# A change to a kernel

A Trainium2 kernel in Tile. Each change is traced through the code before it is run; then its result is given, and at the end why.

## The inputs

From the reference program:

~~~python
D_MODEL = 1024
BATCH = 1
SEQ = 256
DEPTH = 1
HEAD_DIM = 64
GDN_HEADS = 6
GDN_CONV = 4
GDN_CHUNK = 64
GDN_WIDTH = GDN_HEADS * HEAD_DIM
NSA_HEADS = 6
NSA_KV_HEADS = 2
NSA_GROUP = NSA_HEADS // NSA_KV_HEADS
NSA_WIDTH = NSA_HEADS * HEAD_DIM
NSA_KV_WIDTH = NSA_KV_HEADS * HEAD_DIM
CMP_LEN = 32
CMP_STRIDE = 16
CMP_HIDDEN = 256
SEL_BLOCK = 64
SEL_TOPK = 16
WINDOW = 512
Q_BLOCK = 128
FORCED_SCORE = 1e4
POOL_WINDOWS = (2, 4, 8, 16)
POOL_GROUP_DIM = 64
POOL_WIDTH = 4 * POOL_GROUP_DIM
D_MIX = GDN_WIDTH + NSA_WIDTH + POOL_WIDTH
IN_SPLITS = (3 * GDN_WIDTH, GDN_WIDTH, GDN_HEADS, GDN_HEADS, NSA_WIDTH, 6 * NSA_KV_WIDTH, 3 * NSA_HEADS, POOL_WIDTH)
D_IN = 3 * GDN_WIDTH + GDN_WIDTH + GDN_HEADS + GDN_HEADS + NSA_WIDTH + 6 * NSA_KV_WIDTH + 3 * NSA_HEADS + POOL_WIDTH
D_FF = 4 * D_MODEL
EPS = 1e-6
CHUNK = 64
FOX_HEADS = 8
FOX_HEAD_DIM = 64
FOX_WIDTH = FOX_HEADS * FOX_HEAD_DIM
DIFF_HEADS = 4
DIFF_HEAD_DIM = 64
DIFF_V_DIM = 2 * DIFF_HEAD_DIM
def setup_inputs(seed=0):
    out = dict(first_inputs(seed))
    for name, value in second_inputs(seed + 1).items():
        if name != "x":
            out[name + "_2"] = value
    return out
def setup_inputs(seed=0):
    import zlib
    import numpy as np
    out = dict(_drawn_inputs(seed))
    spreads = {}
    factors = {'norm_mix': 2.941,
     'gdn_norm': 5.953,
     'nsa_q_norm': 8.0,
     'nsa_k_norm': 8.0,
     'g_mix_2': 4.197,
     'lam_q1_2': 8.0,
     'lam_k1_2': 6.343,
     'lam_q2_2': 3.446,
     'lam_k2_2': 2.944,
     'g_subln_2': 4.478,
     'g_moe_2': 5.411,
     'b_group_2': 4.885,
     'b_expert_2': 6.787,
     'g_final_2': 5.639}
    for name, (base, spread) in spreads.items():
        noise = np.random.default_rng([zlib.crc32(name.encode()), seed]).standard_normal(out[name].shape)
        drawn = base * np.exp(spread * noise) if base else spread * noise
        out[name] = __import__('jax').numpy.asarray(drawn.astype(out[name].dtype))
    for name, factor in factors.items():
        out[name] = (out[name] * factor).astype(out[name].dtype)
    return out
~~~

## The kernel

This version passes the check below. Parts that the changes do not touch are left out, as marked.

~~~python
import math
from contextlib import ExitStack, contextmanager
import numpy as np
import concourse.bass as bass
import concourse.tile as tile
from concourse import mybir
from concourse._compat import with_exitstack
F32 = mybir.dt.float32
F32R = mybir.dt.float32r
BF16 = mybir.dt.bfloat16
I32 = mybir.dt.int32
AF = mybir.ActivationFunctionType
OP = mybir.AluOpType
AX = mybir.AxisListType
PSUM = bass.MemoryType.PSUM
P = 128
T = 256
D = 1024
NEG = -1e30
EPS = 1e-6
RING = 6
SPL = dict(k="g", nq="p", ks=None, v="a", q="g", kc=None, u="g", z=None)
BK = dict(k="acc", v="acc", q="acc", nq="acc", ks="mg", kc="acc", u="mn", z="acc", a0="mn", a1="acc", a2="mn", a3="acc", a4="mn", a5="acc")
ORDER1 = ("nq k k gates k k nq gates k nq low v nq nq ks ks ks nq low kc ks ks low ks np v np v np v v v dbl "
          "dbl a4 q a0 dbl a4 q prep a4 q dbl q q dbl kc low dbl kc prep kc dbl dbl sol sol kc sol a0 sol q "
          "sco sol a1 sco sco a1 u kc rec z a2 cmp u u rec a1 a0 u u a2 a3 rec rec u a3 cmp rec a5 a2 y pm cmp "
          "rec z z a5 prep z a3 z z cmp pm fin rec a5 no fin o pm fin no")
SPL2 = dict(fq="p", fk="a", fv="g", dq="g", dk=None, dv=None, g0="g", g1="a", g2="g", g3="a", pa="a", pb=None, o0=None, o1=None, o2=None)
BK2 = dict(fq="acc", fk="acc", fv="acc", dq="acc", dk="acc", dv="acc", g0="acc", g1="acc", g2="acc", g3="acc")
ORDER2 = ("fk x x fq fk fk fk fk lam fq fq fv fq fq fq x fg fg fk fv fv fv fv fv dk f1 f1 dk f2 f1 f2 f1 dq f0 "
          "f0 f0 dk f2 f0 f3 f0 f2 f3 f2 f3 f1 dk dk dq dq dq dq f3 dv dq dk dv dv dv g0 dv d3 f3 d0 d0 g0 g0 "
          "g0 g0 pa d1 g1 dv g2 d1 d1 d1 d2 d3 d2 d0 d2 d2 d3 d0 d3 g1 g1 g1 g1 sn sn g1 g2 g0 pb g2 g2 g3 g2 "
          "g3 g3 g2 g3 g3 wo wo m0 m0 m0 m0 m0 m1 m1 m1 m1 g3 out m1")
S1 = 5
SLOTS = "wxyz01234dcbarrrrrrfegh"
AHEAD = 13
BGT = 1
OUT = ((0, 4), (4, 6), (6, 8))
NPAIR = 16
POOL_W = (2, 4, 8, 16)
def _pack(items, dtype=np.float64):
    off, arrs, o = {}, [], 0
    for name, a in items:
        a = np.asarray(a, dtype).reshape(P, -1)
        off[name] = (o, a.shape[1])
        arrs.append(a)
        o += a.shape[1]
    return off, np.concatenate(arrs, axis=1)
def _const_arrays():
    p = np.arange(P)[:, None]
    j = np.arange(P)[None, :]
    j64 = np.arange(64)[None, :]
    same = (p // 64) == (j // 64)
    z = [("idn", p == j), ("ONE", np.ones((P, P)))]
    f = [("TI", same & (p <= j)),
# ... lines 56 to 63 left out
    f.append(("QM4", (i // 16 % 2 == 1) & (r // 16 == i // 16 - 1)))
    f.append(("QM5", np.broadcast_to(r < 32, (P, 32))))
    k = np.arange(T)[None, :]
    f.append(("RCNT", np.concatenate(
        [1.0 / np.minimum(k + 1.0, np.where(p < 64, POOL_W[2 * a], POOL_W[2 * a + 1])) for a in range(2)], 1)))
    d = [("UT", p <= k),
# ... lines 70 to 74 left out
    u = [("SUX", (p <= j) - 256.0 * (p == j)), ("ONEX", np.ones((P, P)))]
# ... lines 76 to 78 left out
    f.append(("CMP01", cv))
    b = [("idb", p == j),
         ("CM", np.where(j <= p, 0.0, NEG)),
# ... lines 82 to 84 left out
    b.append(("SLI", np.concatenate([(p == j) * 2.0 ** (-2.0 * h) for h in range(1, 5)], 1)))
    for tt in range(2):
        q = tt * 128 + p
        kk = np.arange(128 * (tt + 1))[None, :]
        b.append((f"DIST{tt}", np.where(kk // 64 <= q // 64, -np.abs(q - kk), NEG)))
# ... lines 90 to 136 left out
def run(steps):
    for _ in steps:
        pass
@with_exitstack
def fused_kernel(ctx, tc, I, out, dbg=None):
    nc = tc.nc
    V, S, G, PE = nc.vector, nc.scalar, nc.gpsimd, nc.tensor
    dump = dbg if dbg is not None else (lambda n, ap: None)
    cst = ctx.enter_context(tc.tile_pool(name="cst", bufs=1))
    ring = ctx.enter_context(tc.tile_pool(name="ring", bufs=RING, reuse_waits="tile"))
    tail = ctx.enter_context(ExitStack())
    early = ctx.enter_context(ExitStack())
    cs1 = early.enter_context(tc.tile_pool(name="cs1", bufs=1, side="right", reuse_waits="tile"))
    cs2 = tail.enter_context(tc.tile_pool(name="cs2", bufs=1, reuse_waits="tile"))
    dr = ctx.enter_context(tc.tile_pool(name="dr", bufs=1, space=bass.MemoryType.DRAM))
    ps = []
    @contextmanager
    def banks(name, **n):
        with tc.tile_pool(name=name, bufs=1, space=PSUM, reuse_waits="tile") as p_:
            ps.append((p_, n))
# ... lines 157 to 164 left out
    acc, mx, mg, mn = psum("acc"), psum("mx"), psum("mg"), psum("mn")
# ... lines 166 to 172 left out
    p1 = cs1.tile([P, off[0, "n"]], F32, name="p1")
# ... lines 174 to 176 left out
    S.dma_start(p1, I["p1"])
# ... lines 178 to 183 left out
    p2 = cs1.tile([P, off[1, "n"]], F32, name="p2")
    p4 = cs2.tile([P, off[3, "n"]], F32, name="p4")
    def late_inputs():
        nc.sync.dma_start(cf, I["cf"])
        nc.sync.dma_start(cb, I["cb"])
        nc.sync.dma_start(p2, I["p2"])
# ... lines 190 to 196 left out
        K.cm = cs3.tile([P, _CM.shape[1]], F32, name="cm")
        K.p3 = cs3.tile([P, off[2, "n"]], F32, name="p3")
        nc.sync.dma_start(K.cm, I["cm"])
        nc.sync.dma_start(K.p3, I["p3"])
        K.one = cs3.tile([P, 1], BF16, name="one")
        V.memset(K.one, 1.0)
    def C(name):
        for d, t in ((_C0_OFF, c0), (_CM_OFF, K.cm), (_CF_OFF, cf), (_CD_OFF, cd), (_CU_OFF, cu)):
            if name in d:
                o, n = d[name]
                return t[:, o:o + n]
    def CB(name):
        o, n = _CB_OFF[name]
        return cb[:, o:o + n]
    def PR(name):
        for i, t in enumerate((p1, p2, K.p3, p4, p5)):
# ... lines 213 to 215 left out
    K = Ctx()
    K.cm = K.p3 = None
    idn, idb = C("idn"), CB("idb")
# ... lines 219 to 234 left out
    def split(w32, pool, eng=None, tag="w"):
# ... lines 236 to 242 left out
        else:
            S.activation(hi, w32, AF.Copy)
        (G if eng == "p" else V).tensor_tensor(lo, w32, hi.bitcast(F32), op=OP.subtract)
        return hi, lo
    def mm3(o, a, b, start, stop):
        PE.matmul(o, a[0], b[0], start=start, stop=False)
        PE.matmul(o, a[0], b[1], start=False, stop=False)
        PE.matmul(o, a[1], b[0], start=False, stop=stop)
    def rsqrt_(pool, y, m, scale, eps, tag):
# ... lines 252 to 255 left out
        G.tensor_tensor(y, m, mhalf[:m.shape[0]].to_broadcast(list(m.shape)), op=OP.pow)
    class Rows:
        def __init__(self, src, gain, name, tiles, bank=mn):
# ... lines 259 to 261 left out
        def turn(self, n):
            for c in range(4 * n, 4 * n + 4):
                if c % 2 == 0:
                    pt = self.bank((P, 2, 2, P), name="ptx")
                    for k in range(2):
                        for t in range(2):
                            PE.transpose(pt[:, k, t], self.src[:, t, (c + k) * P:(c + k) * P + P], idn)
                pv = pt[:, c % 2].rearrange("p a b -> p (a b)")
                hi, lo = self.hi[:, c], self.lo[:, c]
                if self.gain is None:
                    S.activation(hi, pv, AF.Copy)
                    V.tensor_tensor(lo, pv, hi.bitcast(F32), op=OP.subtract)
                else:
                    S.activation(hi, pv, AF.Copy, scale=self.gain[:, c:c + 1])
                    V.scalar_tensor_tensor(lo, pv, self.gain[:, c:c + 1], hi.bitcast(F32),
                                           op0=OP.mult, op1=OP.subtract)
# ... lines 278 to 281 left out
        def rms(self):
            q = s8.tile([P, 2], F32, name="ssum", bufs=2)
            V.tensor_reduce(q, self.ss, axis=AX.X, op=OP.add)
# ... lines 285 to 292 left out
    def lin_few(xT, w, n, pool, evac, tag="rtt"):
        wh, wl = split(w, pool, "a", tag="few")
        o = mg((n, T), name="acc_few")
        for k in range(8):
            ks = slice(k * n, k * n + n)
            mmc(o, (wh[:, ks], wl[:, ks]), (xT[0][:, k], xT[1][:, k]), k == 0, k == 7)
        a = pool.tile([n, T], F32, tag=tag, name="rtt")
        S.activation(a, o, AF.Copy)
        pt = mg((P, 2, n), name="prtt")
        for t in range(2):
            PE.transpose(pt[:, t], a[:, t * P:t * P + P], idn[:n, :n])
            evac(t, pt[:, t])
    def lin_tok(xT, wv, n, pool, evac, tsel=None, nk=8, order=None, eng=None, acc=acc):
        hi, lo = xT[0], xT[1]
        sel = tsel or (lambda t: slice(t * P, t * P + P))
        o = [acc(name="acc_t") for t in range(2)]
        for i, k in enumerate(order or range(nk)):
            wk_ = split(wv[k], pool, eng)
            for t in range(2):
                mm3(o[t][:, :n], (hi[:, k, sel(t)], lo[:, k, sel(t)]), wk_, i == 0, i == nk - 1)
# ... lines 313 to 316 left out
    def lin_chan(xT, wv, cols, pool, evac, eng=None, bank=acc):
        hi, lo = xT[0], xT[1]
        nb = len(cols)
        o = [bank((P, 2, T), name="acc_c") for _ in range((nb + 1) // 2)]
# ... lines 321 to 329 left out
    def mmc(o, a, b, start, stop):
        PE.matmul(o, a[0], b[0], start=start, stop=False, skip_group_check=True)
        PE.matmul(o, a[0], b[1], start=False, stop=False, skip_group_check=True)
        PE.matmul(o, a[1], b[0], start=False, stop=stop, skip_group_check=True)
    K.__dict__.update({k: v for k, v in locals().items() if k != "K"})
    K.right = ctx.enter_context(ExitStack())
    with ExitStack() as st:
        K.rp = st.enter_context(tc.tile_pool(name="rt", bufs=1, reuse_waits="tile"))
        s8 = st.enter_context(tc.tile_pool(name="s8", bufs=1, reuse_waits="tile"))
        K.sp = st.enter_context(tc.tile_pool(name="sp", bufs=1, reuse_waits="tile"))
        K.s8 = s8
        K.s8a = lambda dt, name: s8.tile([P, 8, T], dt, name=name, tag="s8", bufs=2)
        K.st8 = st.enter_context(ExitStack())
# ... lines 343 to 352 left out
        K.y = [[yp.tile([P, 512], F32, name=f"y{t}{n}") for n in range(2)] for t in range(2)]
# ... lines 354 to 358 left out
def block1(K):
    nc, tc, I = K.nc, K.tc, K.I
    V, S, G, PE = K.V, K.S, K.G, K.PE
    C, CB, PR, idn, idb, mg, acc, dump = K.C, K.CB, K.PR, K.idn, K.idb, K.mg, K.acc, K.dump
# ... lines 363 to 484 left out
def ffn(K):
    nc, tc, I = K.nc, K.tc, K.I
    V, S, G, PE = K.V, K.S, K.G, K.PE
    xt = K.xt
    with ExitStack() as st:
# ... lines 490 to 494 left out
        V.tensor_tensor(r2, r, r, op=OP.mult)
# ... lines 496 to 509 left out
        for j in range(8):
# ... lines 511 to 513 left out
            hh = wk.tile([P, 4, T], F32R, name="hh", bufs=2)
# ... lines 515 to 524 left out
        _, hh, hl, W2 = last
        K.x2 = K.Rows(xt, K.PR("g_mix2"), "xT2", (K.s8a, K.s8a), K.mg)
# ... lines 527 to 536 left out
def pool_mix(K, wk, uT, yT):
    V, S, G, PE, C, PR, mn = K.V, K.S, K.G, K.PE, K.C, K.PR, K.mn
# ... lines 539 to 544 left out
        s = [wk.tile([P, T], F32, name=f"ps{a}{i}", tag="s1", bufs=S1) for i in range(2)]
# ... lines 546 to 558 left out
        py = mn((P, T), name="pyc")
# ... lines 560 to 566 left out
class Nsa:
    def __init__(self, K, wk):
        self.K, self.wk = K, wk
    def prep(self, gat):
        K, wk, nq, ksw = self.K, self.wk, self.nq, self.ksw
        V, S, G, PE = K.V, K.S, K.G, K.PE
        C, CB, PR, idn, idb, mn, dump = K.C, K.CB, K.PR, K.idn, K.idb, K.mn, K.dump
        I = K.I
# ... lines 575 to 580 left out
        V.tensor_reduce(ss, sq, axis=AX.X, op=OP.add)
# ... lines 582 to 587 left out
        qT = t3("qT", (P, 3, T), "q")
# ... lines 589 to 606 left out
        kT = t3("kT", (P, 2, T), "k")
# ... lines 608 to 614 left out
        S.activation(sg, gat, AF.Exp, scale=-1.0)
        V.tensor_scalar(sg, sg, 1.0, None, op0=OP.add)
        V.reciprocal(sg, sg)
        sg = sg.rearrange("p t (h b) -> p t h b", b=3)
        self.qT, self.kT, self.sg = qT, kT, sg
        self.oT = t3("oT", (P, 3, T), "b")
    def attn(self, n, mn):
        K, wk = self.K, self.wk
        qT, kT, ksw, sg, oT = self.qT, self.kT, self.ksw, self.sg, self.oT
        V, S, G, PE = K.V, K.S, K.G, K.PE
        CB, idn, idb = K.CB, K.idn, K.idb
        t, g = divmod(n, 3)
        nk = P * (t + 1)
        sc, pr, PT = [], [], []
        sm = wk.tile([P, 2, 2], F32, name="sm", bufs=2)
# ... lines 630 to 636 left out
        for k in range(2):
            nm = wk.tile([P, 2], F32, name="nm", bufs=4)
            V.tensor_reduce(nm, sc[k], axis=AX.X, op=OP.max, negate=True)
            pr.append(wk.tile([P, 2, T], F32, name="pr", bufs=4))
# ... lines 641 to 645 left out
        for k in range(2):
# ... lines 647 to 649 left out
            ptr = mn((P, 2, t + 1, P), name="ptr")
# ... lines 651 to 653 left out
            PT.append(wk.tile([P, 2, 2, P], F32, name="PT", bufs=3))
# ... lines 655 to 659 left out
        po = mn((P, P), name="po")
# ... lines 661 to 669 left out
    def compress(self, rbc):
        K, wk, kvc = self.K, self.wk, self.kvc
        V, S, G, PE = K.V, K.S, K.G, K.PE
        C, CB, PR, idn, idb, mn, dump = K.C, K.CB, K.PR, K.idn, K.idb, K.mn, K.dump
        I = K.I
# ... lines 675 to 721 left out
        S.activation(kcs, pkc, AF.Square, accum_out=kss)
# ... lines 723 to 739 left out
    def out(self, yT):
        K, wk = self.K, self.wk
        oT, qT, sg, kcT, vcr = self.oT, self.qT, self.sg, self.kcT, self.vcr
        V, S, G, PE = K.V, K.S, K.G, K.PE
        C, CB, idn, idb, mn = K.C, K.CB, K.idn, K.idb, K.mn
# ... lines 745 to 748 left out
        for k in range(2):
            pss = mn((P, 2, 3, 16), name="pcs")
            h = slice(64 * k, 64 * k + 64)
            for t in range(2):
                for g in range(3):
                    PE.matmul(pss[:, t, g], qT[h, g, t * P:t * P + P], kcT[h, k], start=t == 0 and g == 0, stop=False,
                              skip_group_check=True)
# ... lines 756 to 773 left out
        for g in range(3):
            h = slice(32 * g, 32 * g + 32)
            po = mn((P, T), name="poc")
# ... lines 777 to 781 left out
def bc(ap, shape, axis):
    ix = [slice(None)] * len(ap.shape)
    ix.insert(axis, None)
    return ap[tuple(ix)].to_broadcast(list(shape))
# ... lines 786 to 789 left out
    S.activation(a, a, AF.Exp, scale=-1.0)
    S.activation(a, a, AF.Ln, bias=1.0)
    V.scalar_tensor_tensor(o, x, 0.0, a, op0=OP.max, op1=OP.add)
    return o
class Gdn:
    def __init__(self, K, wk, qkv, ba):
        self.K, self.wk, self.qkv, self.ba = K, wk, qkv, ba
# ... lines 797 to 803 left out
    def gates(self):
        K, wk, ba, t3 = self.K, self.wk, self.ba, self.t3
        V, S, G, PE, C, CB, PR, mg, idb = K.V, K.S, K.G, K.PE, K.C, K.CB, K.PR, K.mg, K.idb
        H = 6
        beta = wk.tile([P, 2, H], F32, name="beta")
        S.activation(beta, ba[:, :, 0:6], AF.Exp, scale=-1.0)
        V.tensor_scalar(beta, beta, 1.0, None, op0=OP.add)
# ... lines 811 to 820 left out
        V.tensor_tensor(rD, bc(C("GT"), (P, 12, 64), 1), bc(g, (P, 12, 64), 2), op=OP.mult)
        rE = t3("rE", "b")
        G.tensor_tensor(rE, bc(C("LE"), (P, 12, 64), 1), bc(g, (P, 12, 64), 2), op=OP.mult)
# ... lines 824 to 826 left out
        for lhs, rhs, msk, dst in ((C("TI"), rD, CB("MS"), DL), (C("TS"), rE, CB("MT"), DT)):
            for t in range(2):
                pd = K.mn((P, H, 64), name="pd")
                PE.matmul(pd, lhs, rhs[:, t * H:t * H + H], start=True, stop=False)
                PE.matmul(pd, idb, bc(msk, (P, H, 64), 1), start=False, stop=True)
                S.activation(dst[:, t * H:t * H + H], pd, AF.Exp)
        pg = mg((P, 4, 12), name="pg")
        for i, m in enumerate((C("TI"), C("TS"), C("CI")[:, :P], C("CI")[:, P:])):
# ... lines 835 to 838 left out
    def sums(self, b0, name):
        K = self.K
        sq = self.t3("sq" + name, "g", (P, 3, T))
        K.S.activation(sq, self.qkv[:, b0:b0 + 3], AF.Square)
        ps = K.mg((P, 2, 6), name="ps" + name)
        for t in range(2):
            for a in range(3):
                K.PE.matmul(ps[:, t, 2 * a:2 * a + 2], sq[:, a, t * P:t * P + P], K.C("BO"), start=True, stop=True)
        return ps.rearrange("p t h -> p (t h)")
    def lower(self):
        K, wk, t3, ch, vw = self.K, self.wk, self.t3, self.ch, self.vw
        nc, V, S, G, PE, C, CB, mg = K.nc, K.V, K.S, K.G, K.PE, K.C, K.CB, K.mg
        H = 6
# ... lines 852 to 854 left out
        V.tensor_scalar(ak, pss, EPS, None, op0=OP.add)
# ... lines 856 to 858 left out
        V.tensor_tensor(bk, beta, ik, op=OP.mult)
        V.tensor_tensor(DL, DL, bc(bk, (P, 12, 64), 2), op=OP.mult)
        L = DL
# ... lines 862 to 874 left out
        B = wk.tile([96, 16, 16], F32, name="B", tag="s1", bufs=S1)
# ... lines 876 to 882 left out
        for j in range(15):
            n = 15 - j
            t_ = tmp[:, :n * (j + 1)].rearrange("p (r s) -> p r s", r=n)
            G.tensor_tensor(t_, B[:, j + 1:, j:j + 1].to_broadcast([96, n, j + 1]),
                            Y[:, 0, j:j + 1, :j + 1].to_broadcast([96, n, j + 1]), op=OP.mult)
            G.tensor_tensor(Y[:, 0, j + 1:, :j + 1], Y[:, 0, j + 1:, :j + 1], t_, op=OP.subtract)
# ... lines 889 to 894 left out
        X, XT = t3("X", "e"), t3("XT", "f")
        for e, q, dst in ((V, 1, XT), (G, 0, X)):
            e.tensor_tensor(dst.rearrange("p i (a s) -> p i a s", a=4), bc(XC[:, q], (P, 12, 4, 16), 2),
                            bc(C("BM").rearrange("p (a s) -> p a s", a=4), (P, 12, 4, 16), 1), op=OP.mult)
        self.L, self.X, self.XT, self.ak, self.ik = L, X, XT, ak, ik
    def prep(self):
        K, wk, t3, qkv = self.K, self.wk, self.t3, self.qkv
        V, PE, mn, idn = K.V, K.PE, K.mn, K.idn
        H = 6
        eg, beta = self.eg, self.beta
        fk = wk.tile([P, 12], F32, name="fk")
        V.tensor_tensor(fk, eg[:, 0], beta, op=OP.mult)
        V.tensor_tensor(fk, fk, self.ik, op=OP.mult)
        fv = wk.tile([P, 12], F32, name="fvb")
        K.rsqrt_(wk, fv, self.ak, 1.0, 0.0, "fvb")
        V.tensor_tensor(fv, fv, beta, op=OP.mult)
# ... lines 911 to 913 left out
        for t in range(2):
            sl = slice(t * H, t * H + H)
            pk = mn((P, H, 64), name="pk")
            for a in range(3):
                PE.transpose(pk[:, 2 * a:2 * a + 2].rearrange("p a b -> p (a b)"), qkv[:, 3 + a, t * P:t * P + P], idn)
            V.tensor_tensor(K1[:, t], pk, bc(fk[:, sl], (P, H, 64), 2), op=OP.mult)
            V.tensor_tensor(kd[:, t], pk, bc(eg[:, 1, sl], (P, H, 64), 2), op=OP.mult)
        yield
        for t in range(2):
            sl = slice(t * H, t * H + H)
            pv = mn((P, H, 64), name="pv")
            for a in range(3):
                PE.transpose(pv[:, 2 * a:2 * a + 2].rearrange("p a b -> p (a b)"), qkv[:, 6 + a, t * P:t * P + P], idn)
            V.tensor_tensor(vb[:, t], pv, bc(fv[:, sl], (P, H, 64), 2), op=OP.mult)
    def double(self):
        K, wk, t3 = self.K, self.wk, self.t3
        V, PE, C, mg = K.V, K.PE, K.C, K.mg
        H = 6
        L, X, XT = self.L, self.X, self.XT
# ... lines 933 to 936 left out
        for l, Q, src, qm in ((4, Q4, XT, C("QM4")), (5, Q5, XT[:, :, 32:], C("QM5"))):
            n, b = 32 >> l, 1 << l
            rhs = blk(Q4, 4, 1) if l == 4 else Q5
            for t in range(2):
                sl = slice(t * H, t * H + H)
                pq = mg((P, H, Q.shape[2]), name="pq")
                for c in range(2):
                    h = slice(64 * c, 64 * c + 64)
                    for i in range(t * H, t * H + H):
                        PE.matmul(pq[h, i - t * H], L[h, i], src[h, i], start=True, stop=True)
                V.tensor_tensor(Q[:, sl], pq, bc(qm, tuple(pq.shape), 1), op=OP.mult)
                yield
            for t in range(2):
                sl = slice(t * H, t * H + H)
                pa = mg((P, 2, H, n, b), name="pa")
                for c in range(2):
                    h = slice(64 * c, 64 * c + 64)
                    for i in range(t * H, t * H + H):
                        PE.matmul(pa[h, 0, i - t * H], X[h, i], rhs[h, i], start=True, stop=True)
                xo = blk(XT, l, 1)[:, sl]
                if l == 4:
                    for c in range(2):
                        h = slice(64 * c, 64 * c + 64)
                        for i in range(t * H, t * H + H):
                            PE.matmul(pa[h, 1, i - t * H], Q[h, i], blk(X, l, 0)[h, i], start=True, stop=True)
                V.tensor_tensor(xo, xo, pa[:, 0], op=OP.subtract)
                if l == 4:
                    xe = blk(X, l, 0)[:, sl]
                    V.tensor_tensor(xe, xe, pa[:, 1], op=OP.subtract)
                yield
    def solve(self):
        K, wk, t3 = self.K, self.wk, self.t3
        V, S, G, PE, mg, idn, qkv = K.V, K.S, K.G, K.PE, K.mg, K.idn, self.qkv
        H = 6
# ... lines 971 to 973 left out
        for c in range(2):
            h = slice(64 * c, 64 * c + 64)
# ... lines 976 to 980 left out
            S.activation(wT[:, c], pw, AF.Copy)
            yield
        for t in range(2):
            pu = mg((P, H, 64), name="pu")
            for c in range(2):
                h = slice(64 * c, 64 * c + 64)
# ... lines 987 to 992 left out
        for hp in range(2):
            h = slice(64 * hp, 64 * hp + 64)
# ... lines 995 to 998 left out
        K, wk, t3, ch, vw = self.K, self.wk, self.t3, self.ch, self.vw
        V, PE, mg = K.V, K.PE, K.mg
# ... lines 1001 to 1014 left out
    def recur(self):
        K, wk, t3, ch, vw = self.K, self.wk, self.t3, self.ch, self.vw
        V, S, G, PE, mg = K.V, K.S, K.G, K.PE, K.mg
        H = 6
# ... lines 1019 to 1024 left out
        for n in range(4):
            t, c = divmod(n, 2)
            h = slice(64 * c, 64 * c + 64)
            if n:
                for hp in range(2):
                    q = slice(64 * hp, 64 * hp + 64)
# ... lines 1031 to 1034 left out
                    V.tensor_tensor(u, u, pvn[h], op=OP.subtract)
            if n < 3:
# ... lines 1037 to 1039 left out
                if n:
                    sd = wk.tile([P, 3, 64], F32, name="sd", bufs=2)
                    V.tensor_tensor(sd, st[n], bc(gl[:, t, c], (P, 3, 64), 2), op=OP.mult)
# ... lines 1043 to 1049 left out
    def out(self, t, st):
        K, wk, ch = self.K, self.wk, self.ch
        V, G, PE, mg = K.V, K.G, K.PE, K.mg
        H = 6
        PQ, U, y = self.PQ, self.U, self.y[:, t]
        yv = y.rearrange("p (a b) d -> p a b d", b=2)
        for hp in range(2):
            q = slice(64 * hp, 64 * hp + 64)
# ... lines 1058 to 1062 left out
            V.tensor_tensor(yv[:, :, hp], po1, bc(e0, (P, 3, 64), 2), op=OP.mult)
        po2 = mg((P, H, 64), name="po2")
        for c in range(2):
            h = slice(64 * c, 64 * c + 64)
            for i in range(H):
                PE.matmul(po2[h, i], PQ[h, t * H + i], U[h, t, i], start=True, stop=True)
        V.tensor_tensor(y, y, po2, op=OP.add)
        osq = self.t3(f"osq{t}", "g", (P, H, 64))
        V.tensor_tensor(osq, y, y, op=OP.mult)
        ss = wk.tile([P, H], F32, name="ssO", bufs=2)
        V.tensor_reduce(ss, osq, axis=AX.X, op=OP.add)
# ... lines 1074 to 1076 left out
        V.tensor_tensor(y, y, bc(rO, (P, H, 64), 2), op=OP.mult)
    def finish(self, z, yT):
        K, wk, y = self.K, self.wk, self.y
        V, S, G, PE, mg, idn = K.V, K.S, K.G, K.PE, K.mg, K.idn
        H = 6
        for t in range(2):
            zv = z[:, t].rearrange("p (h d) -> p h d", h=H)
            G.tensor_tensor(zv, zv, bc(K.PR("gng"), (P, H, 64), 1), op=OP.mult)
# ... lines 1085 to 1087 left out
        for a in range(3):
            py = mg((P, 2, P), name="py")
            for t in range(2):
                PE.transpose(py[:, t], y[:, t, 2 * a:2 * a + 2].rearrange("p a b -> p (a b)"), idn)
            pf = py.rearrange("p a b -> p (a b)")
            S.activation(yT[0][:, a], pf, AF.Copy)
            V.tensor_tensor(yT[1][:, a], pf, yT[0][:, a].bitcast(F32), op=OP.subtract)
def attn_probs(K, wk, sc, off, nk, tag):
    V, S = K.V, K.S
    nm = wk.tile([P, 1], F32, name=tag + "m", tag=tag + "m", bufs=4)
    V.tensor_reduce(nm, sc[:, off:off + nk], axis=AX.X, op=OP.max, negate=True)
    pr = wk.tile([P, T], F32, name=tag, tag=tag, bufs=4)
    sm = wk.tile([P, 1], F32, name=tag + "s", tag=tag + "s", bufs=4)
    S.activation(pr[:, :nk], sc[:, off:off + nk], AF.Exp, bias=nm, accum_out=sm)
    V.reciprocal(sm, sm)
    return pr, sm
def block2(K):
    nc, tc, I = K.nc, K.tc, K.I
    V, S, G, PE = K.V, K.S, K.G, K.PE
    C, CB, PR, idn, idb, mg, mn, acc, dump = K.C, K.CB, K.PR, K.idn, K.idb, K.mg, K.mn, K.acc, K.dump
    xt, sp, xT = K.xt, K.sp, K.x2
    with ExitStack() as st:
        st3 = st.enter_context(ExitStack())
        wk = st3.enter_context(tc.tile_pool(name="wk2", bufs=1, reuse_waits="tile"))
        K.last_inputs()
        K.slots = {"r": K.ring, "0": K.right.enter_context(tc.tile_pool(name="ringb", bufs=1, side="right", reuse_waits="tile"))}
        K.experts = Experts(K)
        st2 = ExitStack()
        w_in = I["w_in_2"][0]
        r = xT.rms()
        early = K.slots["1"] = K.right.enter_context(tc.tile_pool(name="ringc", bufs=1, side="right", reuse_waits="tile"))
        half = []
        for i in "0123":
            t = early.tile([P, 2048], F32, tag=i, name="att" + i)
            half += [t[:, :1024], t[:, 1024:]]
        we = st2.enter_context(tc.tile_pool(name="wk2e", bufs=1, side="right", reuse_waits="tile"))
        fqT, fkT, fv, dqT, dkT, dv, ob, osq = half
        fqT, fkT, dqT, dkT = [a.rearrange("p (c t) -> p c t", t=T) for a in (fqT, fkT, dqT, dkT)]
        fv, dv = [a.rearrange("p (t n) -> p t n", t=2) for a in (fv, dv)]
# ... lines 1127 to 1135 stand in the diff
            V.tensor_scalar(dg[:, t], idn, r[:, t:t + 1], None, op0=OP.mult)
            PE.matmul(prb[:, t * P:t * P + P], C("ONE"), dg[:, t], start=True, stop=True)
        S.activation(rbc, prb, AF.Copy)
        blocks = [slice(i * P, i * P + P) for i in range(4)]
        def chan(c0, name, o, mul):
            def steps():
                W = K.load(w_in[:, c0:c0 + 512], "w2_" + name)
                yield
                yield from K.lin_chan(xT, W, blocks, sp, lambda j, pv: V.scalar_tensor_tensor(o[:, j], pv, mul, rbc, op0=OP.mult, op1=OP.mult),
                                      eng=SPL2[name], bank=getattr(K, BK2[name]))
            return steps()
        def tok(c0, name, o):
            def steps():
                W = K.load(w_in[:, c0:c0 + 512], "w2_" + name)
                yield
                yield from K.lin_tok(xT, W, 512, sp, lambda t, pv: S.activation(o[:, t], pv, AF.Copy, scale=r[:, t:t + 1]),
                                     eng=SPL2[name], acc=getattr(K, BK2[name]))
            return steps()
        gsub = we.tile([P, 1], F32, name="gsub")
        nlam = we.tile([P, 1], F32, name="nlam")
        def forget():
# ... lines 1157 to 1171 stand in the diff
            V.tensor_scalar(gsub, PR("gsub"), 1.0 - lam_init, None, op0=OP.mult)
            G.tensor_tensor(lq, pq[:, 0:2], pq[:, 2:4], op=OP.mult)
            lsum = we.tile([P, 2], F32, name="lsum")
            V.tensor_reduce(lsum, lq, axis=AX.X, op=OP.add)
            S.activation(lsum, lsum, AF.Exp)
            V.tensor_tensor(nlam, lsum[:, 1:2], lsum[:, 0:1], op=OP.subtract)
            V.tensor_scalar(nlam, nlam, -lam_init, None, op0=OP.add)
            yield
        def transpose_probs(pr, t, ptr):
# ... lines 1181 to 1232 stand in the diff
            po = mn((P, 2, P), name="dpo")
            vs = slice(h * P, h * P + P)
            PE.matmul(po[:, 0], PT[:, :P], dv[:, 0, vs], start=True, stop=True)
            PE.matmul(po[:, 1], PT[:, P:T], dv[:, 0, vs], start=True, stop=False)
            PE.matmul(po[:, 1], PT[:, T:], dv[:, 1, vs], start=False, stop=True)
            V.tensor_copy(ob[:, :, h], po)
        obT = (wk.tile([P, 4, T], F32R, name="obTh"), wk.tile([P, 4, T], F32R, name="obTl"))
        def sub_norm():
            ob8 = ob.rearrange("p t h e -> p (t h) e")
            G.tensor_tensor(osq, ob8, ob8, op=OP.mult)
            oss = we.tile([P, 8], F32, name="oss")
            V.tensor_reduce(oss, osq, axis=AX.X, op=OP.add)
            orr = we.tile([P, 8], F32, name="orr")
            K.rsqrt_(we, orr, oss, 1.0 / P, EPS, "orr")
            V.tensor_tensor(ob8, ob8, bc(orr, (P, 8, P), 2), op=OP.mult)
            yield
            for h in range(4):
                pt = mn((P, 2, P), name="pobT")
                for t in range(2):
                    PE.transpose(pt[:, t], ob[:, t, h], idn)
                pv = pt.rearrange("p a b -> p (a b)")
                S.activation(obT[0][:, h], pv, AF.Copy, scale=gsub)
                V.scalar_tensor_tensor(obT[1][:, h], pv, gsub, obT[0][:, h].bitcast(F32), op0=OP.mult, op1=OP.subtract)
# ... lines 1256 to 1260 left out
        def gates(j):
            js = slice(j * 512, j * 512 + 512)
# ... lines 1263 to 1279 left out
        def w_o():
            for n in range(2):
                for o in ((0, 512),) if n == 0 else ((512, 256), (768, 256)):
                    wo.append(K.load(I["w_o_2"][0][:, o[0]:o[0] + o[1]], f"w_o{n}"))
                yield
        ys = []
        def mix(n):
            ns = slice(n * 512, n * 512 + 512)
            y = gate[:, :, :D]
            if not ys:
                ys.append(K.Rows(y, None, "yT2", (K.s8a, K.s8a)))
# ... lines 1291 to 1297 left out
            yield from K.lin_tok(oaT, [w[:, ns] for w in wp["a"]], 512, sp, eva, nk=4, eng=SPL2["pa"])
            yield from K.lin_tok(obT, [w[:, ns] for w in wp["b"]], 512, sp, evb, nk=4, eng=SPL2["pb"])
# ... lines 1300 to 1304 left out
        def out():
            K.router = Router(K)
            for i, (c0, c1) in enumerate(OUT):
                cs = slice(c0 * P, c1 * P)
# ... lines 1309 to 1316 left out
        def ahead():
            for _ in range(AHEAD):
                K.experts.next()
                yield
        steps = dict(fg=forget(), lam=lam(), sn=sub_norm(), fq=chan(0, "fq", fqT, 0.125), fk=chan(512, "fk", fkT, 1.0),
                     fv=tok(1024, "fv", fv), dq=chan(1544, "dq", dqT, 0.125), dk=chan(2056, "dk", dkT, 1.0),
                     dv=tok(2568, "dv", dv),
                     pa=w_pa(), pb=w_pb(), wo=w_o(), m0=mix(0), m1=mix(1), out=out(), x=ahead())
        for i in range(4):
            steps[f"f{i}"], steps[f"d{i}"], steps[f"g{i}"] = fox(i), diff(i), gates(i)
        for i in ORDER2.split():
# ... lines 1328 to 1330 left out
class Experts:
    def __init__(self, K):
        self.K, self.n, self.tiles = K, 0, {}
        self.todo = [(p, nm, h, g) for p in range(NPAIR) for nm in ("w1_2", "w3_2", "w2_2") for h in range(2)
                     for g in (((0,), (1,)) if p < NPAIR - 1 else ((0, 1),))]
    def next(self):
        K = self.K
        p, nm, h, gs = self.todo.pop(0)
        parts = []
        for g in gs:
# ... lines 1341 to 1349 left out
            if len(gs) == 1:
                parts.append([(v, src)])
            elif nm != "w2_2":
                parts.append([(v[:, k:k + 2], src[:, k:k + 2]) for k in (0, 2)])
            else:
                v = t.rearrange("p (c n) -> p c n", c=c)
                cs = w.rearrange("(p c) n -> p c n", c=c)[:, :, h * (n // 2):(h + 1) * (n // 2)]
                parts.append([(v[:, k:k + 1], cs[:, k:k + 1]) for k in range(c)] if h == 0 else
# ... lines 1358 to 1367 left out
class Router:
    def __init__(self, K):
        self.K, self.wk = K, K.rp
# ... lines 1371 to 1378 left out
        self.pl = K.mn((P, 2, 36), name="plg")
    def part(self, i, c0, c1):
        K, wk, xt = self.K, self.wk, self.K.xt
        V, S, PE = K.V, K.S, K.PE
# ... lines 1383 to 1387 left out
        for c in range(c0, c1, 2):
            h2 = K.hp.tile([P, 2, T], F32, name="hT3", bufs=2)
            for k in range(2):
                pt = K.mg((P, 2, P), name="phT")
                for t in range(2):
                    PE.transpose(pt[:, t], xt[:, t, (c + k) * P:(c + k + 1) * P], K.idn)
                pv = pt.rearrange("p t q -> p (t q)")
                h = hT[c + k] = h2[:, k]
                if k:
                    S.activation(h, pv, AF.Copy, scale=g[:, c + k:c + k + 1])
                else:
                    V.tensor_scalar(h, pv, g[:, c:c + 1], None, op0=OP.mult)
        for c in range(c0, c1):
            for t in range(2):
                PE.matmul(self.pl[:, t], hT[c][:, t * P:t * P + P], wr[:, c],
                          start=c == 0 and t == 0, stop=c == 7, skip_group_check=True)
    def logits(self):
        K, wk, V = self.K, self.wk, self.K.V
        s = wk.tile([P, 2], F32, name="ssum3")
        V.tensor_reduce(s, self.ss, axis=AX.X, op=OP.add)
# ... lines 1408 to 1411 left out
    def finish(self):
        K, lg = self.K, self.lg
        V, G, PE, C, xt = K.V, K.G, K.PE, K.C, K.xt
        def residual(n, t, q):
            ns = slice(n * 512 + q, n * 512 + q + 256)
            PE.matmul(K.y[t][n][:, q:q + 256], K.idn, xt[:, t, ns], start=q == 0, stop=False, skip_group_check=True)
# ... lines 1418 to 1424 left out
        tri = C("TRI").rearrange("p (e f) -> p e f", f=8)
        for t in range(2):
            V.tensor_tensor(d[:, 4 * t:4 * t + 4], bc(el[:, t], (P, 4, 8, 8), 2), bc(el[:, t], (P, 4, 8, 8), 3),
                            op=OP.subtract)
        G.tensor_tensor(dg, bc(gl, (P, 2, 4, 4), 2), bc(gl, (P, 2, 4, 4), 3), op=OP.subtract)
        V.tensor_tensor(cg, dg, bc(tri[:, :4, :4], (P, 2, 4, 4), 1), op=OP.is_ge)
        V.tensor_tensor(c, d, bc(tri, (P, 8, 8, 8), 1), op=OP.is_ge)
        n, ng = tmp[:, 1088:1152].rearrange("p (r e) -> p r e", e=8), tmp[:, 1152:1160]
        V.tensor_reduce(ng.rearrange("p (t g) -> p t g", t=2), cg, axis=AX.X, op=OP.add)
        V.tensor_scalar(ng, ng, 0.0, None, op0=OP.is_equal)
        V.tensor_reduce(n, c, axis=AX.X, op=OP.add)
        A = self.A.rearrange("p t g e -> p (t g) e")
        V.scalar_tensor_tensor(A, n, 1.5, bc(ng, (P, 8, 8), 2), op0=OP.is_lt, op1=OP.mult)
        Af = self.A.rearrange("p t g e -> p t (g e)")
        self.pr = pr = K.mx((P, 2, 32), name="prk")
        PE.matmul(pr, C("SUX"), Af, start=True, stop=False)
        i = PE.matmul(pr[:, 1], C("ONEX"), Af[:, 0], start=False, stop=True)
        with K.tc.issue_after(i.ins):
            residual(*todo[-1])
    def weights(self):
        K, lg = self.K, self.lg
        V, S, G = K.V, K.S, K.G
# ... lines 1447 to 1450 left out
        V.tensor_reduce(m, el, axis=AX.X, op=OP.max)
        V.tensor_reduce(gm, gl, axis=AX.X, op=OP.max)
        G.tensor_tensor(x, el, bc(m, (P, 2, 4, 8), 3), op=OP.subtract)
        G.tensor_tensor(gx, gl, bc(gm, (P, 2, 4), 2), op=OP.subtract)
# ... lines 1455 to 1458 left out
        V.tensor_reduce(gs, gx, axis=AX.X, op=OP.add)
        V.tensor_reduce(den, x, axis=AX.X, op=OP.add)
        V.tensor_tensor(den, den, gs, op=OP.mult)
        V.reciprocal(den, den)
        G.tensor_tensor(x, x, bc(den, (P, 2, 32), 2), op=OP.mult)
        for t in range(2):
            rt = self.r[:, t:t + 1]
            V.tensor_scalar(self.Wr[:, t, :, :2], x[:, t].rearrange("p (e b) -> p e b", b=2), rt, None, op0=OP.mult)
            V.tensor_copy(self.Wr[:, t, :, 2:], bc(rt, (P, 16, 1), 2))
def moe(K):
    nc, tc, I = K.nc, K.tc, K.I
    V, S, G, PE = K.V, K.S, K.G, K.PE
    C, PR, idn, mx, acc = K.C, K.PR, K.idn, K.mx, K.acc
# ... lines 1472 to 1476 left out
    with ExitStack() as st:
        wk = st.enter_context(tc.tile_pool(name="wk3", bufs=1, reuse_waits="tile"))
        parts = [(0, slice(0, 512)), (1, slice(0, 256)), (1, slice(256, 512))]
        ss = wk.tile([P, 2, 2], F32, name="ss4")
        with tc.tile_pool(name="wx", bufs=1, reuse_waits="tile") as wx, \
                tc.tile_pool(name="ringe", bufs=1, reuse_waits="tile") as K.slots["3"]:
# ... lines 1483 to 1490 left out
            def slots(p_):
                o = wx.tile([P, 2, 2, CAP], F32, name="oh")
                sl = bc(bc(C("IOTA1")[:, :CAP], (P, 2, CAP), 1), (P, 2, 2, CAP), 1)
                if p_ == 0:
                    for t in range(2):
                        V.scalar_tensor_tensor(o[:, t], bc(rt.pr[:, t, :2], (P, 2, CAP), 2), 256.0, sl[:, t],
                                               op0=OP.add, op1=OP.is_equal)
                    rt.last = V.scalar_tensor_tensor(rk, rt.pr, 256.0, rt.A.rearrange("p t g e -> p t (g e)"), op0=OP.add, op1=OP.mult)
                else:
                    V.tensor_tensor(o, sl, bc(rk[:, :, 2 * p_:2 * p_ + 2], (P, 2, 2, CAP), 3), op=OP.is_equal)
                return o.rearrange("p t g s -> p t (g s)")
            def gather(oh, xe, c0, n):
# ... lines 1503 to 1506 left out
                V.tensor_tensor(xe[:, c0:c0 + n], pg, bc(gmo[:, c0:c0 + n], (P, n, P), 2), op=OP.mult)
# ... lines 1508 to 1518 left out
            def scatter(todo, stop):
                pT, parts_ = todo
                for n, q, halves in parts_:
                    for k, ok in enumerate(halves):
                        for t in range(2):
                            mm(y[t][n][:, q], pT[:, t], ok, start=False, stop=stop and k == 1, skip_group_check=True)
            late, over = None, {}
            items = overflow_items(K, wk, wx, rt.A.rearrange("p t g e -> p t (g e)"), rk, W, CAP, over)
            for p_ in range(NPAIR):
# ... lines 1528 to 1579 left out
                po = [acc(name="po_e") for _ in range(3 if end else 2)]
# ... lines 1581 to 1618 left out
        s2 = wk.tile([P, 2], F32, name="ssum4")
        V.tensor_reduce(s2, ss, axis=AX.X, op=OP.add)
# ... lines 1621 to 1629 left out
def overflow_items(K, wk, wq, A, rk, W, CAP, r):
    nc, V, S, G, PE, C, mx, idn = K.nc, K.V, K.S, K.G, K.PE, K.C, K.mx, K.idn
    NE, NI = 32, 8
# ... lines 1633 to 1638 left out
    V.tensor_scalar(n, cnt, float(CAP), None, op0=OP.is_gt)
# ... lines 1640 to 1648 left out
    V.tensor_scalar(sel, d, n, None, op0=OP.is_lt)
    V.scalar_tensor_tensor(sel, d, 0.0, sel, op0=OP.is_ge, op1=OP.mult)
    nbase = wq.tile([NE, NI], F32, name="onb")
    V.tensor_scalar(nbase, d, -float(P), -float(CAP), op0=OP.mult, op1=OP.add)
    V.tensor_tensor(nbase, nbase, sel, op=OP.mult)
# ... lines 1654 to 1656 left out
    for i, src in enumerate((rk, W)):
# ... lines 1658 to 1663 left out
        po = mx((P, 2, NI), name="porw")
# ... lines 1665 to 1679 left out
def overflow(K, items, y, squares):
    nc, tc, I = K.nc, K.tc, K.I
    V, S, G, PE, C, mx, acc, idn = K.nc.vector, K.S, K.G, K.PE, K.C, K.mx, K.acc, K.idn
# ... lines 1683 to 1685 left out
    with tc.tile_pool(name="wko", bufs=1, reuse_waits="tile") as wk, tc.For_i(0, n, 1):
# ... lines 1687 to 1724 left out
        V.tensor_tensor(a, a, ph[1], op=OP.mult)
# ... lines 1726 to 1730 left out
        po = [acc(name="ovo") for _ in range(2)]
# ... lines 1732 to 1766 left out
    for n, (_, a) in zip(("p1", "p2", "p3", "p4", "p5"), _params(inputs)):
# ... lines 1768 to 1774 left out
    I = {n[3:-5]: nc.dram_tensor(n, a.shape, mybir.dt.from_np(a.dtype), kind="ExternalInput").ap()
         for n, a in arrays.items()}
# ... lines 1777 to 1781 left out
~~~

## The check

Each version is built for the chip and then run in the instruction-level simulator with its race detector on. The run must end, and the outputs must be finite and agree with the reference within bounds. A version can fail by a data race, a semaphore race, a deadlock, NaN or inf, wrong values, a read of memory that it has not written, or a refusal by the build. The simulator fills memory that was never written with NaN and refuses most reads of bytes that still belong to an earlier tile. Tile gives a tile its slot at its first write; tiles of one tag take their slots in the order in which the code first writes them, while other ready work may be reordered; a deadlock over slots is found when the kernel is built. The race detector takes semaphore waits and drains, with what follows from them, as order. Queue order serves between TensorE's matmuls and transposes, except in the row-tile case below; on another engine it does not order a compute instruction's write after an earlier compute instruction's read, whatever the distance. It also counts as data races, when nothing orders them, two engines on one PSUM bank and 32-partition quadrant, reads included; two matmuls from different row tiles of one tiling mode into one bank and quadrant; and two Pool instructions in which different Q7 cores both read or both write the same 16 partitions, the cores being counted from each operand's start partition. A wait on an engine's compute instruction covers its earlier compute instructions. Most reads of SBUF or PSUM bytes last written under another tensor's name are refused, padding included.

## Change 1, to the kernel above

~~~diff
--- before.py
+++ after.py
@@ -1127,9 +1127,8 @@
         ob, osq = ob.rearrange("p (t h e) -> p t h e", t=2, h=4), osq.rearrange("p (k e) -> p k e", e=P)
         lq = we.tile([P, 2, 64], F32, name="lq")
         dg = we.tile([P, 2, P], F32, name="dg")
-        nFh = we.tile([8, T], F32R, name="nFh")
-        nFl = we.tile([8, T], F32R, name="nFl")
-        sel8 = we.tile([8, 8], F32R, name="sel8")
+        nF = we.tile([P, T], F32R, name="nF")
+        sel8 = we.tile([P, 8], F32R, name="sel8")
         rbc = we.tile([P, T], F32, name="rbc")
         prb = mn((P, T), name="prb")
         for t in range(2):
@@ -1157,15 +1156,20 @@
             lf = we.tile([P, 2, 8], F32, name="lf")
             K.lin_few(xT, PR("wff"), 8, we, lambda t, pv: V.scalar_tensor_tensor(lf[:, t], pv, r[:, t:t + 1], PR("bfg"),
                                                                                  op0=OP.mult, op1=OP.add), "dg")
-            V.tensor_copy(sel8, idn[:8, :8])
+            with nc.allow_low_precision(reason="zeros and ones"):
+                V.tensor_reduce(sel8, idn.rearrange("p (g j) -> p j g", g=4)[:, :8], axis=AX.X, op=OP.add)
+            sx = we.tile([P, 2, 4, 32], F32, name="sx")
+            G.memset(sx, 0.0)
             yield
             V.tensor_scalar(lf, lf, -1.0, None, op0=OP.mult)
             sf = softplus(V, S, we, lf, [P, 2, 8], "fsp")
-            pF = mn((8, T), name="pF")
-            PE.matmul(pF, sf[:, 0], C("UT"), start=True, stop=False)
-            PE.matmul(pF[:, P:], sf[:, 1], C("UT")[:, :P], start=False, stop=True)
-            S.activation(nFh, pF, AF.Copy)
-            V.tensor_tensor(nFl, pF, nFh.bitcast(F32), op=OP.subtract)
+            G.tensor_copy(sx[:, :, :, :8], bc(sf, (P, 2, 4, 8), 2))
+            pF = mn((P, T), name="pF")
+            PE.matmul(pF, sx[:, 0].rearrange("p g j -> p (g j)"), C("UT"), start=True, stop=False)
+            PE.matmul(pF[:, P:], sx[:, 1].rearrange("p g j -> p (g j)"), C("UT")[:, :P], start=False, stop=True)
+            S.activation(nF, pF, AF.Copy)
+            for q in (32, 96):
+                V.tensor_tensor(nF[q:q + 32], pF[q:q + 32], nF[q:q + 32].bitcast(F32), op=OP.subtract)
         def lam():
             pq = PR("lq").rearrange("p (a b) -> p a b", a=4)
             lam_init = 0.8 - 0.6 * math.exp(-0.3 * 0)
@@ -1181,52 +1185,63 @@
             for kb in range(t + 1):
                 PE.transpose(ptr[:, kb * T + t * P * (1 - kb):][:, :P], pr[:, kb * P:kb * P + P], idn)
         oaT = (wk.tile([P, 4, T], F32R, name="oaTh"), wk.tile([P, 4, T], F32R, name="oaTl"))
+        def products(sc, qT, kT, b):
+            for t in range(2):
+                nk = P * (t + 1)
+                for i in range(2):
+                    hh = slice(64 * i, 64 * i + 64)
+                    PE.matmul(sc[i][:, t * P:t * P + nk], qT[hh, b, t * P:t * P + P], kT[hh, b, :nk],
+                              start=t == 0, stop=False, skip_group_check=True)
         def fox(b):
-            po = None
+            sc = [mn((P, 384), name="fsc") for _ in range(2)]
+            products(sc, fqT, fkT, b)
+            for t in range(2):
+                nk = P * (t + 1)
+                for i in range(2):
+                    hh = slice(64 * i, 64 * i + 64)
+                    PE.matmul(sc[i][:, t * P:t * P + nk], sel8[hh, 2 * b + i:2 * b + i + 1].to_broadcast([64, P]), nF[hh, :nk],
+                              start=False, stop=False, skip_group_check=True)
             for i in range(2):
-                h, hh = 2 * b + i, slice(64 * i, 64 * i + 64)
-                sc = mn((P, 384), name="fsc")
                 for t in range(2):
-                    nk = P * (t + 1)
-                    o = sc[:, t * P:t * P + nk]
-                    PE.matmul(o, fqT[hh, b, t * P:t * P + P], fkT[hh, b, :nk], start=t == 0, stop=False, skip_group_check=True)
-                    PE.matmul(o, sel8[:, h:h + 1].to_broadcast([8, P]), nFh[:, :nk], start=False, stop=False, skip_group_check=True)
-                    PE.matmul(o, sel8[:, h:h + 1].to_broadcast([8, P]), nFl[:, :nk], start=False, stop=False, skip_group_check=True)
-                    PE.matmul(o[:, nk - P:], idb, CB("CM"), start=False, stop=t == 1, skip_group_check=True)
-                yield
+                    PE.matmul(sc[i][:, 2 * t * P:2 * t * P + P], idb, CB("CM"), start=False, stop=t == 1, skip_group_check=True)
+            yield
+            PT = []
+            for i in range(2):
                 ptr = mg((P, 384), name="fptr")
                 for t in range(2):
                     nk = P * (t + 1)
-                    pr, sm = attn_probs(K, we, sc, t * P, nk, "pr")
+                    pr, sm = attn_probs(K, we, sc[i], t * P, nk, "pr")
                     G.tensor_scalar(pr[:, :nk], pr[:, :nk], sm, 1.0, op0=OP.mult, op1=OP.mult)
                     transpose_probs(pr, t, ptr)
-                PT = we.tile([P, 384], F32, name="fPT", tag="PT2", bufs=2)
-                S.activation(PT, ptr, AF.Copy)
+                PT.append(we.tile([P, 384], F32, name="fPT", tag="PT2", bufs=2))
+                S.activation(PT[i], ptr, AF.Copy)
                 yield
-                if not i:
-                    po = mn((P, T), name="fpo")
-                PE.matmul(po[hh], fv[:, 0, h * 64:h * 64 + 64], PT[:, :T], start=True, stop=False)
-                PE.matmul(po[hh, P:], fv[:, 1, h * 64:h * 64 + 64], PT[:, T:], start=False, stop=True)
+            po = mn((P, T), name="fpo")
+            for t in range(2):
+                for i in range(2):
+                    h = 2 * b + i
+                    PE.matmul(po[64 * i:64 * i + 64, t * P:], fv[:, t, h * 64:h * 64 + 64], PT[i][:, t * T:T + t * P],
+                              start=t == 0, stop=t == 1)
             S.activation(oaT[0][:, b], po, AF.Copy)
             V.tensor_tensor(oaT[1][:, b], po, oaT[0][:, b].bitcast(F32), op=OP.subtract)
         sli = CB("SLI")
         def diff(h):
+            sc = [mn((P, 384), name="dsc") for _ in range(2)]
+            products(sc, dqT, dkT, h)
+            for i in range(2):
+                for t in range(2):
+                    PE.matmul(sc[i][:, t * P:2 * t * P + P], sli[:, h * P:h * P + P], CB(f"DIST{t}"),
+                              start=False, stop=t == 1, skip_group_check=True)
+            yield
             ptr = mg((P, 384), name="dptr")
             for t in range(2):
                 nk = P * (t + 1)
-                e = []
-                for i in range(2):
-                    hh = slice(64 * i, 64 * i + 64)
-                    sc = mn((P, T), name="dsc")
-                    PE.matmul(sc[:, :nk], dqT[hh, h, t * P:t * P + P], dkT[hh, h, :nk], start=True, stop=False)
-                    PE.matmul(sc[:, :nk], sli[:, h * P:h * P + P], CB(f"DIST{t}"), start=False, stop=True)
-                    e.append(attn_probs(K, we, sc, 0, nk, "pr"))
-                yield
-                (p1, s1), (p2, s2) = e
+                (p1, s1), (p2, s2) = [attn_probs(K, we, sc[i], t * P, nk, "pr") for i in range(2)]
                 V.tensor_tensor(s2, s2, nlam, op=OP.mult)
                 G.tensor_scalar(p1[:, :nk], p1[:, :nk], s1, 1.0, op0=OP.mult, op1=OP.mult)
                 V.scalar_tensor_tensor(p1[:, :nk], p2[:, :nk], s2, p1[:, :nk], op0=OP.mult, op1=OP.add)
                 transpose_probs(p1, t, ptr)
+                yield
             PT = we.tile([P, 384], F32, name="dPT", tag="PT2", bufs=2)
             S.activation(PT, ptr, AF.Copy)
             yield
~~~

### Trace

1. Inventory, in diff order.
 - Hunk 1: `nFh`, `nFl` [8,T] and `sel8` [8,8] become `nF` [P,T] and `sel8` [P,8], in `we`.
 - Hunk 2: `forget` fills `sel8` by a reduce of `idn`, adds `sx` [P,2,4,32], widens `pF` to 128 partitions, and subtracts on partitions 32-63 and 96-127.
 - Hunk 3: a new `products` helper. `fox` takes two `fsc` banks from `mn` at once, keeps both `fPT` tiles (tag `PT2`, bufs=2) until the end, and takes `fpo` after both. `diff` takes two `dsc` banks up front and yields once per `t`.
 - `ORDER2`, which drives all of these generators, is untouched.

2. Space in `we`, per partition. `nFh` and `nFl` cost 1024 B each; `nF` costs 1024 B and `sx` costs 2*4*32*4 = 1024 B. `sel8` stays at 32 B. The sum does not grow.

3. Is `sel8` right? `idn.rearrange("p (g j) -> p j g", g=4)[:, :8]` gives, at [p, j], the sum over g of idn[p, 32g+j], which is 1 where p % 32 == j. Rows 8-31 of each group are zero in all 8 columns. The F32R output of the reduce sits under `allow_low_precision`, and the values are exact. A Vector reduce along the free axis is legal.

4. Is `nF` right? `G.memset(sx, 0.0)` writes all of `sx`, then the copy puts `sf` in the first 8 of each 32. Pool reads and writes SBUF only. The matmul output row 32g+j is the cumulative sum for head j, and zero for j >= 8. The activation writes the rounded value on all 128 rows, and rows 32-63 and 96-127 then become `pF - hi`. A matmul over rows 0-63 therefore adds hi and lo of head `2*b+i`; rows 64-127 do the same. The old three-term sum is preserved, and all of `nF` is written before `fox` reads it.

5. Do row tiles collide in PSUM? In `products`, `sc[0]` receives rows 0-63 only and `sc[1]` rows 64-127 only. The bias matmul uses the same `hh`, so it stays on the same row tile per bank. The `CM` and `sli` matmuls use all 128 rows, a different tiling mode. The two `sc` tiles hold 1536 B each, and two live tiles never share a bank. No pair of different row tiles of one mode is found in one bank.

6. Accumulation in `sc[i]`. The first matmul has `start=t == 0` over columns 0-127 and clears the bank's bits. The t=1 one has no start, finds clear bits on columns 128-383 and overwrites. Later ones add. For `CM`, 2*t*P is 0 and 256: the diagonal blocks of t=0 and t=1, equal to the old `o[:, nk - P:]`. For `DIST`, t=0 covers 0:128 and t=1 covers 128:384. These are correct.

7. `fpo` values. With t=0, i=0, the matmul writes po[0:64, 0:256] from `PT[0][:, 0:256]`; t=1 adds po[0:64, 128:256] from `PT[0][:, 256:384]`. The column arithmetic `t*T:T+t*P` gives 0:256 and 256:384, as before. i=1 lies on partitions 64-127, hence in other quadrants, so its start does not clear the bits of i=0.

8. Slots of `PT2`. The `fox` steps are now: (1) scores; (2) write PT[0]; (3) write PT[1]; (4) the `po` matmuls. Both `PT` tiles stay live until step 4, where formerly each was read right after its own yield. Lines 1328-1330, the loop body, are left out. Taking one advance per token agrees with the old counts: `fox` had 4 yields and f0 to f3 have 5 tokens each; `diff` had 3 yields and d0 to d3 have 4 tokens each.

9. The tokens `f1 f1 f2 f1 f2 f1 f0 f0 f0 f2 f0 f3 f0 f2 ...` by hand:
 - f1.1 scores; f1.2 writes PT f1a; f2.1 scores; f1.3 writes f1b; f2.2 writes f2a; f1.4 reads f1a and f1b.
 - f0.1 scores; f0.2 writes f0a; f0.3 writes f0b; f2.3 writes f2b; f0.4 reads f0a and f0b; f2.4 reads f2a and f2b.
 The first-write order of `PT2` is f1a, f1b, f2a, f0a, f0b, f2b, over two slots.

10. First trips: f1a and f1b fill the slots. f2a waits for f1a, which f1.4 frees. f1.4 needs f1b (placed) and `fpo` from `mn`. The `fsc` tiles of f2 precede that `fpo` in `mn`, and their readers in `attn_probs` write only `nm`, `pr` and `sm`, so they can drain without `PT2`. This stretch closes.

11. Middle trip: after f1.4, the slots hold f2a and f0a. Who can free one for f0b? f2a is last read by f2.4's matmul t=1, i=0. f0a is last read by f0.4's matmul t=1, i=0. In each case the emitted sequence is (t0,i0), (t0,i1), (t1,i0), (t1,i1), and (t0,i1) reads PT[1]. All four write one PSUM tile on one engine, where the pair keeps queue order. So f0a's release stands behind a read of f0b, which waits for a slot; f2a's release stands behind f2b, which comes after f0b in the tag's order. Both holders wait on tiles that cannot be placed: a cycle.

12. Could (t1,i0) slip ahead of (t0,i1), since their partitions are disjoint (0-63 against 64-127)? That would need per-partition tracking inside one bank. MATMULs run in program order on TensorE per the Trainium skill's tensor engine page, but the skill does not say how the builder orders these two before issue. With the bank treated as a unit the cycle holds.

13. `diff` step count. The new yields are one after the scores, one for each of two `t`, and one after `dPT`: 4, so five advances are needed to reach `V.tensor_copy(ob[:, :, h], po)`. `ORDER2` holds d0 four times, d1 four, d2 four, d3 four. The fourth advance stops at the yield after `S.activation(PT, ptr, AF.Copy)`. At `sn`, `G.tensor_tensor(osq, ob8, ob8, op=OP.mult)` reads `ob` with no printed write to it. Even a drain after the loop would come too late. This is a second fault, visible only in the simulator.

14. Remaining places. `diff` has two `dsc` across extra yields; their readers write only `nm`, `pr` and `sm`. The `pr` ring of 4 is used two at a time and released by the transposes, `p2` of `diff` by `V.scalar_tensor_tensor`; nothing further is found there.

15. Weighing. Two faults stand: the `PT2` cycle at f0.3, found while the kernel is built, and the unwritten `ob` at `sn`, met only in a run. The slot cycle comes first. Should the scheduler free f0a early through disjoint partitions, the unwritten read would remain. The forecast is a deadlock over the two `PT2` slots at build.

Verdict before the run: it deadlocks (chance of passing: 4 in 100).

### Result

The version deadlocked.

~~~text
DeadlockException: Deadlock detected!
Tile w2_2_6766 (needed by I-6767, InstDMACopy from kernel.py::1378) is waiting for a slot of tag 'w' of pool 'ringb' (bufs=1); all of that tag's slots are held by w1_2_4262.
Tile w1_2_6845 (needed by I-6846, InstDMACopy from kernel.py::1378) is waiting for a slot of tag 'x' of pool 'ringb' (bufs=1); all of that tag's slots are held by w1_2_4264.
Tile w1_2_6847 (needed by I-6848, InstDMACopy from kernel.py::1378) is waiting for a slot of tag 'y' of pool 'ringb' (bufs=1); all of that tag's slots are held by w1_2_4545.
Tile w1_2_6849 (needed by I-6850, InstDMACopy from kernel.py::1378) is waiting for a slot of tag 'z' of pool 'ringb' (bufs=1); all of that tag's slots are held by w1_2_6460.
Tile w3_2_6468 (needed by I-6469, InstDMACopy from kernel.py::1378) is waiting for a slot of tag '3' of pool 'ringc' (bufs=1); all of that tag's slots are held by att3_4236.
Tile w3_2_6464 (needed by I-6465, InstDMACopy from kernel.py::1378) is waiting for a slot of tag '1' of pool 'ringc' (bufs=1); all of that tag's slots are held by att1_4234.
Tile fPT_4878 (needed by I-4879, InstActivation from kernel.py::1217) is waiting for a slot of tag 'PT2' of pool 'wk2e' (bufs=2); all of that tag's slots are held by fPT_4813, fPT_4858.
Tile w1_2_6851 (needed by I-6852, InstDMACopy from kernel.py::1378) is waiting for a slot of tag '0' of pool 'ringc' (bufs=1); all of that tag's slots are held by w3_2_6462.
Tile fptr_4960 (needed by I-4968, InstMatmult from kernel.py::1186) is waiting for a slot of tag 'mg' of pool 'ps' (bufs=2); all of that tag's slots are held by fptr_4860, fptr_4912.
Tile w3_2_6466 (needed by I-6467, InstDMACopy from kernel.py::1378) is waiting for a slot of tag '2' of pool 'ringc' (bufs=1); all of that tag's slots are held by att2_4235.
[cut]
~~~

## Trying a fix

Step 11 found it: `fPT_4878` is f0b, and `fPT_4813` and `fPT_4858` are f2a and f0a. The cut message is otherwise downstream. Finish `PT[0]` before `PT[1]`, adding no space. Step 13's count, and score banks held across interleaved `diff` steps, need its yields moved.

~~~diff
--- before.py
+++ after.py
@@ -1218,6 +1218,6 @@
                 yield
             po = mn((P, T), name="fpo")
-            for t in range(2):
-                for i in range(2):
+            for i in range(2):
+                for t in range(2):
                     h = 2 * b + i
                     PE.matmul(po[64 * i:64 * i + 64, t * P:], fv[:, t, h * 64:h * 64 + 64], PT[i][:, t * T:T + t * P],
@@ -1227,4 +1227,5 @@
         sli = CB("SLI")
         def diff(h):
+            yield
             sc = [mn((P, 384), name="dsc") for _ in range(2)]
             products(sc, dqT, dkT, h)
@@ -1233,5 +1234,4 @@
                     PE.matmul(sc[i][:, t * P:2 * t * P + P], sli[:, h * P:h * P + P], CB(f"DIST{t}"),
                               start=False, stop=t == 1, skip_group_check=True)
-            yield
             ptr = mg((P, 384), name="dptr")
             for t in range(2):
@@ -1242,5 +1242,5 @@
                 V.scalar_tensor_tensor(p1[:, :nk], p2[:, :nk], s2, p1[:, :nk], op0=OP.mult, op1=OP.add)
                 transpose_probs(p1, t, ptr)
-                yield
+            yield
             PT = we.tile([P, 384], F32, name="dPT", tag="PT2", bufs=2)
             S.activation(PT, ptr, AF.Copy)
~~~

With `i` outermost, f0a is released before any read of f0b, so two `PT2` slots suffice. `diff` again has three yields for four tokens and drains its `dsc` pair within one step, so `pr` order cannot trap banks. No space is added. The risk is the unprinted size of `mn`, or a race or space fault that the deadlock hid; success seems likely. Chance of passing: 77 in 100.

The patched version passed the check.

The run bears out that the patch cures the fault. It was not run on a chip. It keeps the paired scores but gives up three things: `po` no longer alternates between `PT[0]` and `PT[1]`, the `diff` scores are no longer emitted an advance before the first softmax, and `diff` no longer yields between its two `t`. The counts of advances, step 13's included, rest on the left-out driver loop. No run tested the two `diff` yield moves apart from the loop swap, so their need is not proven.

## Why change 1 failed

The deciding rule comes from the check's stated slot order: a tag's tiles are placed in written order, so a later tile cannot pass one that still waits for a slot. Before the change, each head's `po` matmuls followed its own `PT` copy and read no other head's tile. The matmuls that released a slot thus did not stand behind a read of a later tile of `PT2`.

On a chip. The build stops while the instructions are being ordered, so no program exists and nothing reaches a chip.

The trace in hindsight. The forecast was right. Steps 9 and 11 decided it, and the message settles step 12's doubt: f0a was not released early.

Step 10 is partly false. It says the `fsc` readers "can drain without `PT2`". Their `pr` tiles (`bufs=4`) are freed by transposes into `fptr`, whose two `mg` slots are freed by the copy into a `PT2` tile. The stretch still closes, because f1a and f1b are placed.

Step 14 finds nothing further in `diff`, and that is false by the slot rule. In the failing version `diff` holds its `dptr`, one of the two `mg` slots, from its second advance to its fourth. In the unchanged `ORDER2`, the `dptr` tiles of d0.2 and d3.2 hold both slots when d2.2 needs one. The copies that would free them, in d0.4 and d3.4, write `PT2` tiles that come after d2.4's in the tag's order, and d2.4's copy needs the `dptr` that d2.2 cannot place. The printed message does not show this second cycle, and no run tested it alone.

The patched version has no such cycle. Its copy comes in the third advance, so d0.3 precedes d2.3 and frees a `dptr` slot first.

Steps 8, 9 and 13 rested on the left-out driver loop; steps 10 and 14 also on the unseen `mn` slot count. Step 13's second fault (five advances, four tokens) was not run alone; the patched version has three yields and four tokens per `diff`.

To carry over. When a generator starts holding a tile of a shared tag for longer, or several tiles until a joint use, list that tag's first writes and last reads across all interleaved generators in the unchanged schedule, and recount advances against tokens.
